# Filler matmuls on TensorE during the waits at the head of the MoE phase (routing, positions, pick)

A Trainium2 kernel in raw Bass, reviewed for correctness before it was run.

## The reference

~~~python
import math
import jax, jax.numpy as jnp
from jax import lax
import numpy as np
D_MODEL = 1024
BATCH = 1
SEQ = 256
DEPTH = 2
DN_ALPHA = (2 * DEPTH) ** 0.25
DN_BETA = (8 * DEPTH) ** -0.25
LN_EPS = 1e-5
CONV_WIDTH = D_MODEL // 2
CONV_GROUPS = 8
CONV_TAPS = 3
LRU_WIDTH = D_MODEL // 2
LRU_HEADS = 8
LRU_HEAD_DIM = LRU_WIDTH // LRU_HEADS
LRU_CONV_TAPS = 4
LRU_C = 8.0
L0_IN_COLS = 3 * CONV_WIDTH + 2 * LRU_WIDTH
N_HEADS = 16
HEAD_DIM = 64
N_KV_GROUPS = 4
HEADS_PER_GROUP = N_HEADS // N_KV_GROUPS
KV_WIDTH = N_KV_GROUPS * HEAD_DIM
CMP_STRIDE = 16
CMP_BLOCK = 2 * CMP_STRIDE
CMP_HIDDEN = 256
SEL_BLOCK = 64
N_SEL = 16
WINDOW = 512
Q_BLOCK = 128
ROPE_THETA = 10000.0
L1_IN_COLS = N_HEADS * HEAD_DIM + 6 * KV_WIDTH + 3 * N_HEADS
FORCE = 1e4
NEG = -1e30
TINY = 1e-30
N_GROUPS = 4
EXPERTS_PER_GROUP = 8
N_EXPERTS = N_GROUPS * EXPERTS_PER_GROUP
TOP_K = 2
EXPERT_FF = 512
MOE_BLOCK = 256
kernel_name = "hybrid_conv_rglru_nsa_hiermoe_deepnorm"
F32 = jnp.float32
def _layernorm(x, g, b):
    xf = x.astype(F32)
    mu = jnp.mean(xf, -1, keepdims=True)
    var = jnp.mean(jnp.square(xf - mu), -1, keepdims=True)
    y = (xf - mu) * lax.rsqrt(var + LN_EPS)
    return (y * g.astype(F32) + b.astype(F32)).astype(x.dtype)
def _causal_dwconv(x, w):
    taps, S = w.shape[0], x.shape[1]
    xp = jnp.pad(x, ((0, 0), (taps - 1, 0), (0, 0)))
    y = xp[:, 0:S] * w[0]
    for k in range(1, taps):
        y = y + xp[:, k:k + S] * w[k]
    return y
def _rglru(xc, w_a, b_a, w_x, b_x, lam):
    Bn, S, C = xc.shape
    xh = xc.reshape(Bn, S, LRU_HEADS, LRU_HEAD_DIM)
    r = jax.nn.sigmoid((jnp.einsum('bshi,hij->bshj', xh, w_a).reshape(Bn, S, C) + b_a).astype(F32))
    i = jax.nn.sigmoid((jnp.einsum('bshi,hij->bshj', xh, w_x).reshape(Bn, S, C) + b_x).astype(F32))
    log_a = -LRU_C * r * jax.nn.softplus(-lam.astype(F32))
    a = jnp.exp(log_a)
    mult = jnp.sqrt(jnp.maximum(-jnp.expm1(2.0 * log_a), 0.0))
    u = mult * i * xc.astype(F32)
    def comb(left, right):
        a1, b1 = left
        a2, b2 = right
        return a1 * a2, a2 * b1 + b2
    _, h = lax.associative_scan(comb, (a, u), axis=1)
    return h.astype(xc.dtype)
def _even_mixer(x, w_in, conv_w, lru_conv_w, lru_conv_b, w_a, b_a, w_x, b_x, lam, w_out):
    z = x @ w_in
    W = CONV_WIDTH
    bg, cg, hc, gate, xl = jnp.split(z, [W, 2 * W, 3 * W, 3 * W + LRU_WIDTH], axis=-1)
    y_conv = bg * _causal_dwconv(cg * hc, conv_w)
    xc = _causal_dwconv(xl, lru_conv_w) + lru_conv_b
    y_lru = _rglru(xc, w_a, b_a, w_x, b_x, lam) * jax.nn.gelu(gate)
    return jnp.concatenate([y_conv, y_lru], axis=-1) @ w_out
def _rope(x, cos, sin):
    xf = x.astype(F32)
    x1, x2 = jnp.split(xf, 2, axis=-1)
    c = cos[None, :, None, :]
    s = sin[None, :, None, :]
    return jnp.concatenate([x1 * c - x2 * s, x2 * c + x1 * s], axis=-1).astype(x.dtype)
def _masked_softmax(s, mask):
    s = jnp.where(mask, s, NEG)
    s = s - jnp.max(s, axis=-1, keepdims=True)
    p = jnp.exp(s) * mask
    return p / jnp.maximum(jnp.sum(p, axis=-1, keepdims=True), TINY)
def _compress(k, pe, w1, w2):
    Bn, S, G, dk = k.shape
    ch = k.reshape(Bn, S // CMP_STRIDE, CMP_STRIDE, G, dk)
    blocks = jnp.concatenate([ch[:, :-1], ch[:, 1:]], axis=2)
    blocks = blocks + pe[None, None, :, None, :]
    flat = blocks.transpose(0, 1, 3, 2, 4).reshape(Bn, blocks.shape[1], G, CMP_BLOCK * dk)
    return jax.nn.gelu(flat @ w1) @ w2
def _nsa_mixer(x, w_in, cmp_k_pe, cmp_k_w1, cmp_k_w2, cmp_v_pe, cmp_v_w1, cmp_v_w2, w_out):
    Bn, S, _ = x.shape
    G, R, dk = N_KV_GROUPS, HEADS_PER_GROUP, HEAD_DIM
    z = x @ w_in
    qd = N_HEADS * HEAD_DIM
    cuts = [qd + j * KV_WIDTH for j in range(7)]
    q, kc, vc, ks, vs, kw, vw, gl = jnp.split(z, cuts, axis=-1)
    q = q.reshape(Bn, S, N_HEADS, dk)
    kc, vc, ks, vs, kw, vw = [t.reshape(Bn, S, G, dk) for t in (kc, vc, ks, vs, kw, vw)]
    pos = jnp.arange(S, dtype=F32)
    inv = ROPE_THETA ** (-jnp.arange(0, dk, 2, dtype=F32) / dk)
    ang = pos[:, None] * inv[None, :]
    cos, sin = jnp.cos(ang), jnp.sin(ang)
    q = _rope(q, cos, sin)
    kc = _rope(kc, cos, sin)
    ks = _rope(ks, cos, sin)
    kw = _rope(kw, cos, sin)
    gates = jax.nn.sigmoid(gl.astype(F32)).reshape(Bn, S, G, R, 3)
    kcmp = _compress(kc, cmp_k_pe, cmp_k_w1, cmp_k_w2)
    vcmp = _compress(vc, cmp_v_pe, cmp_v_w1, cmp_v_w2)
    n_cmp = kcmp.shape[1]
    n_slc = S // SEL_BLOCK
    n_top = min(N_SEL, n_slc)
    ksb = ks.reshape(Bn, n_slc, SEL_BLOCK, G, dk).transpose(0, 3, 1, 2, 4)
    vsb = vs.reshape(Bn, n_slc, SEL_BLOCK, G, dk).transpose(0, 3, 1, 2, 4)
    kwp = jnp.pad(kw, ((0, 0), (WINDOW, 0), (0, 0), (0, 0)))
    vwp = jnp.pad(vw, ((0, 0), (WINDOW, 0), (0, 0), (0, 0)))
    c_start = jnp.arange(n_cmp) * CMP_STRIDE
    j_idx = jnp.arange(n_slc)
    j_start = j_idx * SEL_BLOCK
    overlap = ((c_start[:, None] < j_start[None, :] + SEL_BLOCK)
               & (c_start[:, None] + CMP_BLOCK > j_start[None, :])).astype(F32)
    scale = HEAD_DIM ** -0.5
    bidx = jnp.arange(Bn)[:, None, None, None]
    gidx = jnp.arange(G)[None, :, None, None]
    def block(qi):
        qs = qi * Q_BLOCK
        t = qs + jnp.arange(Q_BLOCK)
        qb = lax.dynamic_slice_in_dim(q, qs, Q_BLOCK, 1).reshape(Bn, Q_BLOCK, G, R, dk)
        gb = lax.dynamic_slice_in_dim(gates, qs, Q_BLOCK, 1)
        s_c = jnp.einsum('bqgrd,bcgd->bgrqc', qb, kcmp).astype(F32) * scale
        m_c = (c_start + CMP_BLOCK - 1)[None, :] <= t[:, None]
        p_c = _masked_softmax(s_c, m_c)
        o_c = jnp.einsum('bgrqc,bcgd->bqgrd', p_c.astype(x.dtype), vcmp)
        imp = jnp.einsum('bgrqc,cj->bgqj', p_c, overlap)
        bt = t // SEL_BLOCK
        forced = ((j_idx[None, :] == 0) | (j_idx[None, :] == bt[:, None])
                  | (j_idx[None, :] == bt[:, None] - 1))
        future = j_idx[None, :] > bt[:, None]
        imp = jnp.where(forced, FORCE, jnp.where(future, -FORCE, imp))
        _, sel = lax.top_k(imp, n_top)
        ksel = ksb[bidx, gidx, sel]
        vsel = vsb[bidx, gidx, sel]
        s_s = jnp.einsum('bqgrd,bgqnkd->bgrqnk', qb, ksel).astype(F32) * scale
        kpos = sel[..., None] * SEL_BLOCK + jnp.arange(SEL_BLOCK)
        m_s = (kpos <= t[None, None, :, None, None]).reshape(Bn, G, 1, Q_BLOCK, n_top * SEL_BLOCK)
        p_s = _masked_softmax(s_s.reshape(Bn, G, R, Q_BLOCK, n_top * SEL_BLOCK), m_s)
        p_s = p_s.reshape(Bn, G, R, Q_BLOCK, n_top, SEL_BLOCK).astype(x.dtype)
        o_s = jnp.einsum('bgrqnk,bgqnkd->bqgrd', p_s, vsel)
        kwb = lax.dynamic_slice_in_dim(kwp, qs, WINDOW + Q_BLOCK, 1)
        vwb = lax.dynamic_slice_in_dim(vwp, qs, WINDOW + Q_BLOCK, 1)
        wpos = qs - WINDOW + jnp.arange(WINDOW + Q_BLOCK)
        m_w = ((wpos[None, :] <= t[:, None]) & (wpos[None, :] > t[:, None] - WINDOW)
               & (wpos[None, :] >= 0))
        s_w = jnp.einsum('bqgrd,bkgd->bgrqk', qb, kwb).astype(F32) * scale
        p_w = _masked_softmax(s_w, m_w).astype(x.dtype)
        o_w = jnp.einsum('bgrqk,bkgd->bqgrd', p_w, vwb)
        o = gb[..., 0:1] * o_c + gb[..., 1:2] * o_s + gb[..., 2:3] * o_w
        return o.astype(x.dtype).reshape(Bn, Q_BLOCK, N_HEADS * dk)
    out = lax.map(block, jnp.arange(S // Q_BLOCK))
    out = out.transpose(1, 0, 2, 3).reshape(Bn, S, N_HEADS * dk)
    return out @ w_out
def _hier_moe(x, w_rg, b_rg, w_re, b_re, w_gate, w_up, w_down):
    Bn, S, D = x.shape
    T = Bn * S
    xf = x.reshape(T, D)
    tok_ar = jnp.arange(T)
    lg = (xf @ w_rg).astype(F32) + b_rg.astype(F32)
    pg = jax.nn.softmax(lg, axis=-1)
    g_star = jnp.argmax(lg, axis=-1)
    p_grp = pg[tok_ar, g_star][:, None]
    le = ((xf @ w_re).astype(F32) + b_re.astype(F32)).reshape(T, N_GROUPS, EXPERTS_PER_GROUP)
    pe = jax.nn.softmax(le[tok_ar, g_star], axis=-1)
    v, idx = lax.top_k(pe, TOP_K)
    w = p_grp * v / jnp.sum(v, axis=-1, keepdims=True)
    e = g_star[:, None] * EXPERTS_PER_GROUP + idx
    A = T * TOP_K
    e_flat = e.reshape(A)
    w_flat = w.reshape(A)
    tok = jnp.repeat(tok_ar, TOP_K)
    order = jnp.argsort(e_flat)
    e_s, tok_s, w_s = e_flat[order], tok[order], w_flat[order]
    counts = jnp.bincount(e_flat, length=N_EXPERTS)
    starts = jnp.cumsum(counts) - counts
    padded = (counts + MOE_BLOCK - 1) // MOE_BLOCK * MOE_BLOCK
    pad_end = jnp.cumsum(padded)
    pad_start = pad_end - padded
    dest = pad_start[e_s] + jnp.arange(A) - starts[e_s]
    n_blocks = -(-A // MOE_BLOCK) + N_EXPERTS
    P = n_blocks * MOE_BLOCK
    xs = jnp.zeros((P, D), x.dtype).at[dest].set(xf[tok_s])
    block_e = jnp.minimum(jnp.searchsorted(pad_end, jnp.arange(n_blocks) * MOE_BLOCK, side='right'),
                          N_EXPERTS - 1)
    def expert_block(args):
        xb, eb = args
        h = jax.nn.silu(xb @ w_gate[eb]) * (xb @ w_up[eb])
        return h @ w_down[eb]
    ys = lax.map(expert_block, (xs.reshape(n_blocks, MOE_BLOCK, D), block_e)).reshape(P, D)
    y = jnp.zeros((T, D), x.dtype).at[tok_s].add(ys[dest] * w_s[:, None].astype(x.dtype))
    return y.reshape(Bn, S, D)
def _moe_params(key, prefix):
    k = jax.random.split(key, 7)
    D = D_MODEL
    return {
        prefix + "router_group_w": jax.random.normal(k[0], (D, N_GROUPS), F32) * D ** -0.5,
        prefix + "router_group_b": jax.random.normal(k[1], (N_GROUPS,), F32) * 0.01,
        prefix + "router_expert_w": jax.random.normal(k[2], (D, N_EXPERTS), F32) * D ** -0.5,
        prefix + "router_expert_b": jax.random.normal(k[3], (N_EXPERTS,), F32) * 0.01,
        prefix + "expert_w_gate": jax.random.normal(k[4], (N_EXPERTS, D, EXPERT_FF), F32) * D ** -0.5,
        prefix + "expert_w_up": jax.random.normal(k[5], (N_EXPERTS, D, EXPERT_FF), F32) * D ** -0.5,
        prefix + "expert_w_down": jax.random.normal(k[6], (N_EXPERTS, EXPERT_FF, D), F32)
        * (EXPERT_FF ** -0.5 * DN_BETA),
    }
def _ln_params(key, prefix):
    k1, k2 = jax.random.split(key)
    return {prefix + "_g": 1.0 + 0.02 * jax.random.normal(k1, (D_MODEL,), F32),
            prefix + "_b": 0.02 * jax.random.normal(k2, (D_MODEL,), F32)}
def setup_inputs(seed: int = 0) -> dict:
    key = jax.random.key(seed)
    ks = jax.random.split(key, 32)
    D = D_MODEL
    p = {}
    p["x"] = jax.random.normal(ks[0], (BATCH, SEQ, D), F32)
    p["l0_w_in"] = jax.random.normal(ks[1], (D, L0_IN_COLS), F32) * D ** -0.5
    p["l0_conv_w"] = jax.random.normal(ks[2], (CONV_TAPS, CONV_WIDTH), F32) * CONV_TAPS ** -0.5
    p["l0_lru_conv_w"] = jax.random.normal(ks[3], (LRU_CONV_TAPS, LRU_WIDTH), F32) * LRU_CONV_TAPS ** -0.5
    p["l0_lru_conv_b"] = jax.random.normal(ks[4], (LRU_WIDTH,), F32) * 0.01
    p["l0_lru_w_a"] = jax.random.normal(ks[5], (LRU_HEADS, LRU_HEAD_DIM, LRU_HEAD_DIM), F32) * LRU_HEAD_DIM ** -0.5
    p["l0_lru_b_a"] = jax.random.normal(ks[6], (LRU_WIDTH,), F32) * 0.01
    p["l0_lru_w_x"] = jax.random.normal(ks[7], (LRU_HEADS, LRU_HEAD_DIM, LRU_HEAD_DIM), F32) * LRU_HEAD_DIM ** -0.5
    p["l0_lru_b_x"] = jax.random.normal(ks[8], (LRU_WIDTH,), F32) * 0.01
    u = jax.random.uniform(ks[9], (LRU_WIDTH,), F32, minval=0.9, maxval=0.999)
    a0 = u ** (1.0 / LRU_C)
    p["l0_lru_lambda"] = jnp.log(a0) - jnp.log1p(-a0)
    p["l0_w_out"] = jax.random.normal(ks[10], (CONV_WIDTH + LRU_WIDTH, D), F32) * (D ** -0.5 * DN_BETA)
    p.update(_ln_params(ks[11], "l0_ln1"))
    p.update(_moe_params(ks[12], "l0_"))
    p.update(_ln_params(ks[13], "l0_ln2"))
    ones_kv = jnp.ones((KV_WIDTH,), F32)
    beta_kv = jnp.full((KV_WIDTH,), DN_BETA, F32)
    col_scale = jnp.concatenate([jnp.ones((N_HEADS * HEAD_DIM,), F32), ones_kv, beta_kv, ones_kv, beta_kv,
                                 ones_kv, beta_kv, jnp.ones((3 * N_HEADS,), F32)])
    p["l1_w_in"] = jax.random.normal(ks[14], (D, L1_IN_COLS), F32) * (D ** -0.5) * col_scale[None, :]
    p["l1_cmp_k_pe"] = jax.random.normal(ks[15], (CMP_BLOCK, HEAD_DIM), F32) * 0.02
    p["l1_cmp_k_w1"] = jax.random.normal(ks[16], (CMP_BLOCK * HEAD_DIM, CMP_HIDDEN), F32) * (CMP_BLOCK * HEAD_DIM) ** -0.5
    p["l1_cmp_k_w2"] = jax.random.normal(ks[17], (CMP_HIDDEN, HEAD_DIM), F32) * CMP_HIDDEN ** -0.5
    p["l1_cmp_v_pe"] = jax.random.normal(ks[18], (CMP_BLOCK, HEAD_DIM), F32) * 0.02
    p["l1_cmp_v_w1"] = jax.random.normal(ks[19], (CMP_BLOCK * HEAD_DIM, CMP_HIDDEN), F32) * (CMP_BLOCK * HEAD_DIM) ** -0.5
    p["l1_cmp_v_w2"] = jax.random.normal(ks[20], (CMP_HIDDEN, HEAD_DIM), F32) * CMP_HIDDEN ** -0.5
    p["l1_w_out"] = jax.random.normal(ks[21], (N_HEADS * HEAD_DIM, D), F32) * (D ** -0.5 * DN_BETA)
    p.update(_ln_params(ks[22], "l1_ln1"))
    p.update(_moe_params(ks[23], "l1_"))
    p.update(_ln_params(ks[24], "l1_ln2"))
    return p
def reference(x,
              l0_w_in, l0_conv_w, l0_lru_conv_w, l0_lru_conv_b, l0_lru_w_a, l0_lru_b_a, l0_lru_w_x,
              l0_lru_b_x, l0_lru_lambda, l0_w_out, l0_ln1_g, l0_ln1_b,
              l0_router_group_w, l0_router_group_b, l0_router_expert_w, l0_router_expert_b,
              l0_expert_w_gate, l0_expert_w_up, l0_expert_w_down, l0_ln2_g, l0_ln2_b,
              l1_w_in, l1_cmp_k_pe, l1_cmp_k_w1, l1_cmp_k_w2, l1_cmp_v_pe, l1_cmp_v_w1, l1_cmp_v_w2,
              l1_w_out, l1_ln1_g, l1_ln1_b,
              l1_router_group_w, l1_router_group_b, l1_router_expert_w, l1_router_expert_b,
              l1_expert_w_gate, l1_expert_w_up, l1_expert_w_down, l1_ln2_g, l1_ln2_b):
    mixers = (
        lambda h: _even_mixer(h, l0_w_in, l0_conv_w, l0_lru_conv_w, l0_lru_conv_b, l0_lru_w_a, l0_lru_b_a,
                              l0_lru_w_x, l0_lru_b_x, l0_lru_lambda, l0_w_out),
        lambda h: _nsa_mixer(h, l1_w_in, l1_cmp_k_pe, l1_cmp_k_w1, l1_cmp_k_w2, l1_cmp_v_pe, l1_cmp_v_w1,
                             l1_cmp_v_w2, l1_w_out),
    )
    norms1 = ((l0_ln1_g, l0_ln1_b), (l1_ln1_g, l1_ln1_b))
    norms2 = ((l0_ln2_g, l0_ln2_b), (l1_ln2_g, l1_ln2_b))
    moes = ((l0_router_group_w, l0_router_group_b, l0_router_expert_w, l0_router_expert_b,
             l0_expert_w_gate, l0_expert_w_up, l0_expert_w_down),
            (l1_router_group_w, l1_router_group_b, l1_router_expert_w, l1_router_expert_b,
             l1_expert_w_gate, l1_expert_w_up, l1_expert_w_down))
    for layer in range(DEPTH):
        x = _layernorm(DN_ALPHA * x + mixers[layer](x), *norms1[layer])
        x = _layernorm(DN_ALPHA * x + _hier_moe(x, *moes[layer]), *norms2[layer])
    return x
_drawn_inputs = setup_inputs
def setup_inputs(seed=0):
    import zlib
    import numpy as np
    out = dict(_drawn_inputs(seed))
    spreads = {}
    factors = {'l0_lru_conv_b': 7.359,
     'l0_lru_b_a': 64.0,
     'l0_lru_b_x': 64.0,
     'l0_router_group_b': 8.0,
     'l0_router_expert_b': 25.598,
     'l1_cmp_k_pe': 31.119,
     'l1_cmp_k_w1': 5.682,
     'l1_cmp_k_w2': 4.39,
     'l1_cmp_v_pe': 23.327,
     'l1_router_group_b': 64.0,
     'l1_router_expert_b': 31.259,
     'l1_ln2_g': 8.158,
     'l1_ln2_b': 7.805,
     'l0_ln2_g': 2.708}
    for name, (base, spread) in spreads.items():
        noise = np.random.default_rng([zlib.crc32(name.encode()), seed]).standard_normal(out[name].shape)
        drawn = base * np.exp(spread * noise) if base else spread * noise
        out[name] = __import__('jax').numpy.asarray(drawn.astype(out[name].dtype))
    for name, factor in factors.items():
        out[name] = (out[name] * factor).astype(out[name].dtype)
    return out
~~~

## The kernel before

This version passed the check below.

Parts that the change does not touch are left out, as marked.

~~~python
import concourse.bass as bass
from concourse import mybir
from contextlib import ExitStack
SEQ, D, FF, NE, NG = 256, 1024, 512, 32, 4
CW = 512
KT = D // 128
NT = SEQ // 128
WIN = 64
NSLOT = 2 * SEQ
NPAD = NSLOT + WIN
NWIN = SEQ // WIN
ALPHA = (2 * 2) ** 0.25
LN_EPS = 1e-5
NH, DK, NKV = 16, 64, 4
NBLK = SEQ // 16 - 1
NB = NBLK + 1
SCALE = DK ** -0.5
TINY = 1e-30
RING = 9
GL = 48
L0_COLS = [4 * CW, 3 * CW, CW, 2 * CW, 0]
L0_UNITS = 7
L1_UNITS = 9
MIX_BASE = [0, L0_UNITS + 3 * NE]
EXP_BASE = [L0_UNITS, L0_UNITS + 3 * NE + L1_UNITS]
L1_COLS = [2, 3, 4, 0, 1]
C_ID, C_UP, C_ONE, C_CAUS, C_IOTA, C_EPS, C_ROW, C_ALPHA = 0, 128, 256, 384, 512, 1024, 1025, 1026
N_CONST = 1154
A_ROPE, A_CMPA, A_CMPM, A_OWN, N_ATT = 0, 128, 160, 192, 200
P_CONV, P_LCONV, P_LCB, P_BA, P_BX, P_LAM = 0, 12, 28, 32, 36, 40
N_PARAM = 44
def program(nc, a, out):
    f32, i32, u32 = mybir.dt.float32, mybir.dt.int32, mybir.dt.uint32
    ALU, ACT, AX = mybir.AluOpType, mybir.ActivationFunctionType, mybir.AxisListType
    ctx = ExitStack()
    with ctx:
        def sb(name, shape, dt=f32):
            return ctx.enter_context(nc.sbuf_tensor(name, shape, dt))
        def sem(name):
            return ctx.enter_context(nc.semaphore(name))
# ... lines 41 to 60 left out
        bank = [ctx.enter_context(nc.psum_tensor(f"bank{i}", [128, 512], f32)) for i in range(8)]
        def w_(lo, n, parts=128, p0=0):
            return work[p0:p0 + parts, lo:lo + n]
        ident, upper, ones = cst[:, C_ID:C_ID + 128], cst[:, C_UP:C_UP + 128], cst[:, C_ONE:C_ONE + 128]
        causal, iota = cst[:, C_CAUS:C_CAUS + 128], cst[:, C_IOTA:C_IOTA + 512]
        catt = w_(12320, N_ATT)
# ... lines 67 to 118 left out
        P = w_(10752, 1536).rearrange("p (n s) -> p n s", n=3)
# ... lines 120 to 122 left out
        GB = [2048, 9600]
        S = {n: sem(n) for n in (
# ... lines 125 to 137 left out
        UNITS = 24
# ... lines 139 to 143 left out
        BLOCK_END = [3, 7, 15, 23]
        PT = [ring[:, (MIX_BASE[1] + 5 + i) % RING, :] for i in range(2)]
        GATHER = [0, 1, 7, 2, 3, 0, 1, 7]
# ... lines 147 to 169 left out
        def _(sp):
# ... lines 171 to 175 left out
            def expert_srcs(L, e):
# ... lines 177 to 179 left out
                return [w[bass.ds(e, 1)].rearrange("o (k p) c -> p (o k) c", p=128) for w in (g, u, d)]
            sp.dma_start(ident, a["consts"][:, C_ID:C_ID + 128]).then_inc(S["ident_loaded"], 16)
            sp.dma_start(x_tok[:, :, :], a["x"][0].rearrange("(t p) d -> p t d", p=128)).then_inc(S["x_loaded"], 16)
            for L in range(2):
# ... lines 184 to 222 left out
                                             (S["pv_done"], 4) if m < 7 else (S["resid_ps"], 8 + m - 4)))
                        load(n, src)
                def expert_loads(e, r):
                    for k, src in enumerate(expert_srcs(L, e)):
                        used = ("gu_done", "gu_done", "down_done")[k]
                        sp.wait_ge(S[used], NE * L + e - 2)
                        load(EXP_BASE[L] + 3 * r + k, src)
                with sp.Fori(0, 9) as i:
                    for r in range(3):
                        e = sp.snap(i * 3 + 3 + r)
                        expert_loads(e, r)
                for e in (30, 31):
                    expert_loads(e, e % 3)
                sp.wait_ge(S["offs_ready"], L + 1)
                most = sp.value_load(mxi[0:1, 0:1], min_val=0, max_val=SEQ)
                with sp.If(most > WIN):
                    v = ovf[L]
                    sp.wait_ge(S["down_done"], NE * L + NE - 1)
                    def again(e):
                        srcs = expert_srcs(L, e)
                        if not (type(e) is int and e == 0):
                            sp.wait_ge(v["down"], e * (NWIN - 1))
                        for k, src in enumerate(srcs):
                            dst = ring[:, slot_of(EXP_BASE[L] + k), :].rearrange("p (k c) -> p k c", k=src.shape[1])
                            sp.dma_start(dst, src).then_inc(v[("gate_in", "up_in", "down_in")[k]], 16)
                    again(0)
                    with sp.Fori(1, NE) as e:
                        again(sp.snap(e + 0))
                    sp.wait_ge(v["down"], NE * (NWIN - 1))
            for t in range(NT):
                for h in range(2):
                    sp.wait_ge(S[("x_half", "x_ready")[h]], 6 + t + 1)
                    cs = slice(512 * h, 512 * h + 512)
                    sp.dma_start(out[0, 128 * t:128 * (t + 1), cs], x_tok[:, t, cs]).then_inc(S["out_done"], 16)
            sp.wait_ge(S["out_done"], 64)
        @block.gpsimd
        def _(pool):
            pool.memset(xl[:, :, 0:3], 0.0).then_inc(S["pads_zeroed"], 1)
            pool.memset(cghc[:, :, 0:2], 0.0).then_inc(S["pads_zeroed"], 1)
            def bcast(src, n):
                return src.rearrange("(o n) -> o n", o=1).to_broadcast([128, n])
            def load_gb(L, which):
                g, b = gb_view(L, which)
                k = f"l{L}_ln{which + 1}"
                pool.dma_start(g, bcast(a[k + "_g"], D)).then_inc(S[("gb1_loaded", "gb2_loaded")[which]], 16)
                pool.dma_start(b, bcast(a[k + "_b"], D)).then_inc(S[("gb1_loaded", "gb2_loaded")[which]], 16)
            for L in range(2):
                if L == 1:
                    pool.wait_ge(S["x_ready"], 4)
                    pool.dma_start(glw, a["l1_w_in"][:, 2560:2608].rearrange("(k p) c -> p k c", p=128)).then_inc(S["l1small_loaded"], 16)
                    for u in range(2):
                        pool.dma_start(w2k[:, :, 64 * u:64 * u + 64], a["l1_cmp_k_w2"].rearrange("(m p) c -> p m c", p=128)).then_inc(S["l1small_loaded"], 16)
                    pool.dma_start(w2v, a["l1_cmp_v_w2"].rearrange("(m p) c -> p m c", p=128)).then_inc(S["l1small_loaded"], 16)
                    pool.dma_start(pe_, a["pe"]).then_inc(S["l1small_loaded"], 16)
                    pool.dma_start(catt, a["att_consts"]).then_inc(S["l1small_loaded"], 16)
                    pool.wait_ge(S["ct_ps"], 4)
                    for n in range(2):
                        pool.memset(blk[n][:, :, :, NBLK], 0.0).then_inc(S["blk_zeroed"], 1)
                    pool.wait_ge(S["blk_ready"], 2)
                    pool.memset(kcbd, 0.0).then_inc(S["kc_zeroed"], 1)
                    pool.wait_ge(S["z1_done"], 10)
                    pool.wait_ge(S["kc_zeroed"], 1)
                    for u in range(2):
                        if u:
                            pool.wait_ge(S["kpad_zeroed"], 1)
                        pool.memset(kpad[64 - 64 * u:128 - 64 * u, :, u], 0.0).then_inc(S["kpad_zeroed"], 1)
                    pool.wait_ge(S["kpad_zeroed"], 2)
                    for n in range(UNITS):
                        k = 4 if n < 8 else 2
                        pool.wait_ge(S["rs_ready"], n + 1)
                        pv = P[:, n % 3, :].rearrange("p (k s) -> p k s", k=k)
                        pool.tensor_tensor(pv, pv, arec[:, n % 3, 0:k].unsqueeze(2).to_broadcast([128, k, 512 // k]),
                                           ALU.mult).then_inc(S["p_scaled"], 1)
                if L == 0:
                    pool.wait_ge(S["ylru_ready"], 4)
                else:
                    pool.wait_ge(S["qT_ps"], 4)
                    pool.wait_ge(S["sc_cmp"], 2)
                load_gb(L, 0)
                pool.dma_start(wr, a[f"wr{L}"].rearrange("(k p) n -> p k n", p=128)).then_inc(S["router_loaded"], 16)
                pool.dma_start(rbias[:, :], bcast(a[f"br{L}"], 36)).then_inc(S["rbias_loaded"], 16)
                pool.wait_ge(S["resid_ps"], 8 * L + 4)
                load_gb(L, 1)
                pool.wait_ge(S["x_ready"], 4 * L + 2)
                pool.wait_ge(S["router_ps"], L + 1)
                pool.memset(xsT[:, :, NSLOT:NPAD], 0.0).then_inc(S["pads_zeroed"], 1)
                for h in range(2):
                    pool.wait_ge(*((S["pads_zeroed"], 3 + L) if h == 0 else (S["sel_zeroed"], 2 * L + 1)))
                    pool.memset(sel[h][64 - 64 * h:128 - 64 * h, :], 0.0).then_inc(S["sel_zeroed"], 1)
                pool.wait_ge(S["gather_ps"], 10 * (L + 1))
                pool.wait_ge(S["gather_act"], 5 * (L + 1))
                pool.wait_ge(S["gather_dve"], 5 * (L + 1))
                pool.wait_ge(S["pads_zeroed"], 3 + L)
                pool.wait_ge(S["offs_ready"], L + 1)
                def window(i, s):
                    off = pool.value_load(offi[0:1, bass.ds(i, 1)], min_val=0, max_val=NSLOT)
                    return lambda: pool.tensor_copy(xw, xsT[:, :, bass.ds(off, WIN)]).then_inc(s, 1)
                window(1, S["xw_ready"])()
                with pool.Fori(2, NE) as e:
                    copy = window(e, S["xw_ready"])
                    pool.wait_ge(S["gu_done"], e + NE * L)
                    copy()
                pool.wait_ge(S["gu_done"], NE * (L + 1))
                most = pool.value_load(mxi[0:1, 0:1], min_val=0, max_val=SEQ)
                with pool.If(most > WIN):
                    with pool.Fori(0, NE) as e:
                        for w in range(1, NWIN):
                            window(e + NE * w, ovf[L]["xw"])()
                            pool.wait_ge(ovf[L]["gu"], e * (NWIN - 1) + w)
        @block.tensor
        def _(pe):
            mm, tr = nc.tensor.matmul, nc.tensor.transpose
            def unit(n, k=KT):
                pe.wait_ge(full[slot_of(n)], arrived(n))
                return ring[:, slot_of(n), :].rearrange("p (k c) -> p k c", k=k)
            def transpose_x(t, count):
                for hf in range(2):
                    pe.wait_ge(S[("x_half", "x_ready")[hf]], count)
                    for c in range(4):
                        last = tr(bank[4 + 2 * t + hf][:, 128 * c:128 * c + 128],
                                  x_tok[:, t, 512 * hf + 128 * c:512 * hf + 128 * c + 128], ident)
                    last.then_inc(S["xT_ps"], 1)
            def project_out(L, src, t, h, ks=range(KT)):
                w = unit(MIX_BASE[L] + (5 if L == 0 else 7) + h)
                for k in ks:
                    last = mm(resid(2 * L, t, h), src[t][:, k, :], w[:, k, :], start=(k == 0), stop=(k == KT - 1))
                if ks[-1] == KT - 1:
                    last.then_inc(S["resid_ps"], 1)
            def mixer0():
                pe.wait_ge(S["x_loaded"], 16)
                for t in range(NT):
                    for hf in range(2):
                        for c in range(4):
                            last = tr(bank[2 * t + hf][:, 128 * c:128 * c + 128],
                                      x_tok[:, t, 512 * hf + 128 * c:512 * hf + 128 * c + 128], ident)
                        last.then_inc(S["x0T_ps"], 1)
                pe.wait_ge(S["unit0_half"], 16)
                pe.wait_ge(S["x0T_act"], 2)
                for k in range(KT):
                    if k == 4:
                        pe.wait_ge(S["x0T_dve"], 2)
                        w = unit(0)
                    else:
                        w = ring[:, 0, :].rearrange("p (k c) -> p k c", k=KT)
                    for m in range(4):
                        last = mm(bank[4 + m][:, 0:256], w[:, k, 128 * m:128 * m + 128], xT0[:, k, :], start=(k == 0), stop=(k == KT - 1))
                        if k == KT - 1 and m % 2:
                            last.then_inc(S["z0_done"], 1)
                for u in range(1, 5):
                    w = unit(u)
                    if u >= 3:
                        pe.wait_ge(S["z0_act"], 2 * (u - 1))
                    for m in range(4):
                        for k in range(KT):
                            last = mm(bank[2 * (u % 2) + m // 2][:, 256 * (m % 2):256 * (m % 2) + 256],
                                      w[:, k, 128 * m:128 * m + 128], xT0[:, k, :], start=(k == 0), stop=(k == KT - 1))
                        if m % 2:
                            last.then_inc(S["z0_done"], 1)
                    if u == 1:
                        pe.wait_ge(S["wbd_loaded"], 16)
                        pe.wait_ge(S["xc_ready"], 4)
                        for g in range(8):
                            last = mm(bank[4 + g // 2][:, 256 * (g % 2):256 * (g % 2) + 256], wbd[:, g, :], xc[:, g % 4, :],
                                      start=True, stop=True)
                            if g % 2:
                                last.then_inc(S["gate_ps"], 1)
                pe.wait_ge(S["ylru_ready"], 4)
                pe.wait_ge(S["z0_dve"], 4)
                for t in range(NT):
                    for h in range(2):
                        if t and h:
                            transpose_x(0, 1)
                        project_out(0, [yT[:, :, 128 * u:128 * u + 128] for u in range(NT)], t, h)
            def mixer1():
                for t in range(NT):
                    transpose_x(t, 3 + t)
                pe.wait_ge(S["xT_evac"], 4 * 2)
                def project_in(c, t):
                    w = unit(MIX_BASE[1] + c)
                    if c >= 2:
                        pe.wait_ge(S["z1_evac"], 2 * (c - 2) + t + 1)
                    for k in range(KT):
                        last = mm(bank[2 * (c % 2) + t][:, :], xT1[:, k, 128 * t:128 * t + 128], w[:, k, :],
                                  start=(k == 0), stop=(k == KT - 1))
                    last.then_inc(S["z1_done"], 1)
                def turn_c(n):
                    for t in range(NT):
                        if n == 0:
                            pe.wait_ge(S["kdup_done"], t + 1)
                            pe.wait_ge(S["z1_evac"], t + 1)
                        else:
                            pe.wait_ge(S["ct_evac"], t + 1)
                        for g in range(NKV):
                            last = tr(bank[5 + t][:, 128 * g:128 * g + 128], kd[:, n, t].rearrange("p g u d -> p g (u d)")[:, g, :], ident)
                        last.then_inc(S["ct_ps"], 1)
                def turn_q(t, x, b):
                    for j in range(4):
                        last = tr(bank[b][:, 128 * j:128 * j + 128], qz[:, t, x, j].rearrange("p u d -> p (u d)"), ident)
                    last.then_inc(S["qT_ps"], 1)
                project_in(0, 0)
                project_in(0, 1)
                project_in(1, 0)
                project_in(1, 1)
                pe.wait_ge(S["l1small_loaded"], 96)
                for k in range(KT):
                    last = mm(bank[4][0:GL, 0:SEQ], glw[:, k, :], xT1[:, k, :], start=(k == 0), stop=(k == KT - 1))
                last.then_inc(S["gl_done"], 1)
                turn_c(0)
                project_in(2, 0)
                pe.wait_ge(S["gT_ready"], 1)
                for t in range(NT):
                    last = tr(bank[4][:, 256 + 64 * t:256 + 64 * t + GL], gT[:, 128 * t:128 * t + 128], ident[0:GL, 0:GL])
                last.then_inc(S["gl_done"], 1)
                project_in(2, 1)
                turn_c(1)
                project_in(3, 0)
                project_in(3, 1)
                for b in range(2):
                    pe.wait_ge(S["ct_evac"], 4)
                    pe.wait_ge(S["z1_rope"], 4 + 2 * b)
                    for x in range(2):
                        for t in range(NT):
                            last = tr(bank[5 + b][:, 256 * x + 128 * t:256 * x + 128 * t + 128], krot[:, b, t, x], ident)
                    last.then_inc(S["kT_ps"], 1)
                project_in(4, 0)
                project_in(4, 1)
                w1 = [unit(MIX_BASE[1] + 5 + n, 16) for n in range(2)]
                pe.wait_ge(S["blk_ready"], 2)
                for k in range(16):
                    for n in range(2):
                        last = mm(bank[7][64 * n:64 * n + 64, 0:256], blk[n][:, k].rearrange("p g b -> p (g b)"), w1[n][:, k, :],
                                  start=(k == 0), stop=(k == 15))
                last.then_inc(S["cmp1_done"], 1)
                for t in range(NT):
                    pe.wait_ge(S["z1_rope"], 7 + t)
                    turn_q(t, 0, 2 + t)
                pe.wait_ge(S["cmp1_gelu"], 1)
                for m in range(2):
                    last = tr(bank[7][:, 256 + 128 * m:384 + 128 * m], hc[:, 128 * m:128 * m + 128], ident)
                last.then_inc(S["hc_ps"], 1)
                def compress():
                    pe.wait_ge(S["hc_evac"], 3)
                    pe.wait_ge(S["kpad_ready"], 2)
                    for m in range(2):
                        mm(bank[5][:, 0:64], w2k[:, m, :], hk[:, m, :], start=(m == 0), stop=(m == 1))
                    for x in range(2):
                        for m in range(2):
                            last = mm(bank[5][:, 64 + 64 * x:128 + 64 * x], hx[:, m, x, :], w2v[:, m, :], start=(m == 0), stop=(m == 1))
                    last.then_inc(S["cmp2_done"], 1)
                def scores(n):
                    t, x, j, us = unit_of(n)
                    N = 512 // len(us)
                    if n == 0:
                        pe.wait_ge(S["z1_evac"], 10)
                        pe.wait_ge(S["kpad_ready"], 4)
                        pe.wait_ge(S["qT_evac"], 2)
                    if n == 4:
                        pe.wait_ge(S["qT_evac"], 4)
                    if n >= 3:
                        pe.wait_ge(S["p_exp"], n - 2)
                    for i, u in enumerate(us):
                        last = mm(bank[n % 3][:, N * i:N * i + N], qT[:, t, x, j], kpad[:, x, u, :, 0:128 * (t + 1)], start=True, stop=True)
                    last.then_inc(S["sc_done"], 1)
                def turn(n):
                    if n >= 2:
                        pe.wait_ge(S["pt_evac"], n - 1)
                    if n < 2:
                        pe.wait_ge(S["qT_evac"], 4)
                    pe.wait_ge(S["p_scaled"], n + 1)
                    for i in range(4):
                        last = tr(bank[3 + n % 2][:, 128 * i:128 * i + 128], P[:, n % 3, 128 * i:128 * i + 128], ident)
                    last.then_inc(S["pt_ps"], 1)
                def values(B):
                    t, x = B // 2, B % 2
                    pe.wait_ge(S["pt_evac"], BLOCK_END[B] + 1)
                    if B == 0:
                        pe.wait_ge(S["vbd_ready"], 2)
                        pe.wait_ge(S["kc_evac"], 2)
                    if B >= 2:
                        pe.wait_ge(S["o_evac"], B - 1)
                    ob = bank[5 + x]
                    if t == 0:
                        pt = PT[x][:, 0:2048].rearrange("p (j u b q) -> p u b j q", j=4, u=2, b=2)
                    else:
                        pt = PT[x].rearrange("p (j u b q) -> p u b j q", j=4, u=2, b=4)
                    parts = 2 * (t + 1)
                    def add(i, first=False, end=False):
                        for u in range(2):
                            last = mm(ob[64 * u:64 * u + 64, :], vv[:, i % (t + 1), i // (t + 1), 2 * x + u, :], pt[:, u, i],
                                      start=first, stop=end)
                        return last
                    for i in range(parts - 1):
                        add(i, first=(i == 0))
                    if B == 0:
                        pe.wait_ge(S["pcT_evac"], 1)
                    for j in range(4):
                        for u in range(2):
                            mm(ob[64 * u:64 * u + 64, 128 * j:128 * j + 128], vbd[:, x, 2 * j + u, :], pcT[:, t, x, :], start=False, stop=False)
                    add(parts - 1, end=True).then_inc(S["pv_done"], 1)
                scores(0)
                scores(1)
                scores(2)
                compress()
                for t in range(NT):
                    pe.wait_ge(S["z1_rope"], 9 + t)
                    if t == 0:
                        pe.wait_ge(S["gl_evac"], 4)
                    else:
                        pe.wait_ge(S["qT_evac"], 2)
                    turn_q(t, 1, 4 - t)
                def scores_c(t):
                    pe.wait_ge(S["qT_evac"], 3 + t)
                    pe.wait_ge(S["kc_evac"], 2)
                    for x in range(2):
                        for j in range(4):
                            lo = 32 * (8 * t + 4 * x + j)
                            last = mm(bank[7][:, lo:lo + 32], qT[:, t, x, j], kcbd[:, x].rearrange("p u c -> p (u c)"), start=True, stop=True)
                    last.then_inc(S["sc_cmp"], 1)
                for n in range(UNITS):
                    if n + 3 < UNITS:
                        scores(n + 3)
                    if n == 0:
                        scores_c(0)
                    turn(n)
                    if n == 1:
                        scores_c(1)
                    if n == 4:
                        pe.wait_ge(S["pc_ready"], 1)
                        for t in range(NT):
                            for x in range(2):
                                last = tr(bank[7][:, 256 * t + 128 * x:256 * t + 128 * x + 128],
                                          pc[:, t, 8 * x:8 * x + 8].rearrange("p h c -> p (h c)"), ident)
                        last.then_inc(S["pcT_ps"], 1)
                    if n == 5:
                        values(0)
                    if n > 5 and n - 1 in BLOCK_END:
                        values(BLOCK_END.index(n - 1))
                    if n >= UNITS - 4:
                        pe.wait_ge(S["o_evac"], 2)
                        m = n - (UNITS - 4)
                        project_out(1, oT, 0, 0, range(2 * m, 2 * m + 2))
                values(3)
                project_out(1, oT, 0, 1)
                pe.wait_ge(S["o_evac"], 4)
                project_out(1, oT, 1, 0)
                transpose_x(0, 5)
                project_out(1, oT, 1, 1)
            def moe(L):
                for t in range(NT):
                    if t:
                        transpose_x(t, 4 * L + t + 1)
                    pe.wait_ge(S["router_loaded"], 16 * (L + 1))
                    pe.wait_ge(S["xT_evac"], 4 * (2 * L) + 2 * t + 2)
                    for k in range(KT):
                        last = mm(bank[0][:, 64 * t:64 * t + 36], moe_xT[:, k, 128 * t:128 * t + 128], wr[:, k, :],
                                  start=(k == 0), stop=(k == KT - 1))
                last.then_inc(S["router_ps"], 1)
                am = rt[:, 256:320].rearrange("p (t e) -> p t e", t=NT)
                pe.wait_ge(S["assign_ready"], L + 1)
                mm(bank[1][:, 0:64], upper, am.rearrange("p t e -> p (t e)"), start=True, stop=False)
                mm(bank[1][:, 32:64], ones, am[:, 0, :], start=False, stop=True)
                mm(bank[1][:, 64:96], ones, am[:, 0, :], start=True, stop=False)
                mm(bank[1][:, 64:96], ones, am[:, 1, :], start=False, stop=True).then_inc(S["pos_ps"], 1)
                pe.wait_ge(S["pick_ready"], 2 * L + 1)
                for c in range(KT):
                    for t in range(NT):
                        last = mm(bank[2 + c // 4][:, 128 * (c % 4):128 * (c % 4) + 128], x_tok[:, t, 128 * c:128 * c + 128],
                                  pick[:, t, 0:128], start=(t == 0), stop=(t == NT - 1))
                    if c % 4 == 3:
                        last.then_inc(S["gather_ps"], 1)
                def gather(c):
                    for t in range(NT):
                        last = mm(bank[GATHER[c]][:, 0:384], x_tok[:, t, 128 * c:128 * c + 128], pick[:, t, 128:512],
                                  start=(t == 0), stop=(t == NT - 1))
                    last.then_inc(S["gather_ps"], 1)
                pe.wait_ge(S["pick_ready"], 2 * L + 2)
                gather(0)
                gather(1)
                def gate_up(wg, wu, s, window=xw):
                    for k in range(KT):
                        mm(bank[4][0:64, :], window[:, k, :], wg[:, k, :], start=(k == 0), stop=(k == KT - 1))
                        last = mm(bank[4][64:128, :], window[:, k, :], wu[:, k, :], start=(k == 0), stop=(k == KT - 1))
                    last.then_inc(s, 1)
                def turn(s):
                    for c in range(4):
                        last = tr(bank[5][:, 128 * c:128 * c + 128], gu[:, 128 * c:128 * c + 128], ident)
                    last.then_inc(s, 1)
                def down(wd, hin, s):
                    for k in range(4):
                        mm(bank[6][0:64, :], hin[:, k, :], wd[:, k, 0:512], start=(k == 0), stop=(k == 3))
                        last = mm(bank[6][64:128, :], hin[:, k, :], wd[:, k, 512:1024], start=(k == 0), stop=(k == 3))
                    last.then_inc(s, 1)
                def scatter(s, end=False, extra=False):
                    for t in range(NT):
                        for h in range(2):
                            last = mm(bank[2 * t + h][:, :], sel[h][:, 128 * t:128 * t + 128], yw, start=False, stop=end,
                                      skip_group_check=extra)
                            if end:
                                last.then_inc(S["resid_ps"], 1)
                    if not end:
                        last.then_inc(s, 1)
                def arrive(n0, i, k):
                    pe.wait_ge(full[slot_of(n0)], i * 16 + arrived(n0))
                    return ring[:, slot_of(n0), :].rearrange("p (k c) -> p k c", k=k)
                def expert_in(e, r, i):
                    pe.wait_ge(S["xw_ready"], e + (NE - 1) * L)
                    wg, wu = [arrive(EXP_BASE[L] + 3 * r + k, i, KT) for k in range(2)]
                    gate_up(wg, wu, S["gu_done"])
                def expert_turn(e):
                    pe.wait_ge(S["gu_evac"], e + (NE * L + 1))
                    turn(S["turn_done"])
                def expert_down(e, r, i):
                    pe.wait_ge(S["h_ready"], e + (NE * L + 1))
                    down(arrive(EXP_BASE[L] + 3 * r + 2, i, 4), hT, S["down_done"])
                def expert_out(e, end=False):
                    pe.wait_ge(S["y_evac"], e + (NE * L + 1))
                    pe.wait_ge(S["sel_ready"], e + (NE * L + 1))
                    scatter(S["sc_out"], end)
                pe.wait_ge(S["gather_act"], 5 * L + 1)
                pe.wait_ge(S["gather_dve"], 5 * L + 1)
                gate_up(arrive(EXP_BASE[L], 0, KT), arrive(EXP_BASE[L] + 1, 0, KT), S["gu_done"], xsT[:, :, 0:WIN])
                gather(2)
                gather(3)
                expert_turn(0)
                gather(4)
                pe.wait_ge(S["gather_act"], 5 * L + 2)
                gather(5)
                expert_down(0, 0, 0)
                pe.wait_ge(S["gather_dve"], 5 * L + 2)
                gather(6)
                pe.wait_ge(S["gather_act"], 5 * L + 3)
                gather(7)
                pe.wait_ge(S["gather_dve"], 5 * L + 3)
                pe.wait_ge(S["gather_act"], 5 * L + 4)
                for n in range(2):
                    for c in range(2):
                        for t in range(NT):
                            last = mm(bank[2 + n][:, 256 * c + 128 * t:256 * c + 128 * t + 128],
                                      slotw[:, n, c, t:t + 1].to_broadcast([128, 128]), ident, start=True, stop=True)
                    last.then_inc(S["rows_ps"], 1)
                def alpha_x(t):
                    for h in range(2):
                        mm(bank[2 * t + h][:, :], alpha, x_tok[:, t, 512 * h:512 * h + 512], start=True, stop=False)
                pe.wait_ge(S["gather_dve"], 5 * L + 4)
                pe.wait_ge(S["gather_act"], 5 * (L + 1))
                alpha_x(0)
                expert_in(1, 1, 0)
                expert_turn(1)
                pe.wait_ge(S["rows_evac"], 2 * (L + 1))
                alpha_x(1)
                expert_down(1, 1, 0)
                expert_in(2, 2, 0)
                expert_out(0)
                expert_turn(2)
                expert_out(1)
                with pe.Fori(0, 9) as i:
                    for r in range(3, 6):
                        expert_in(i * 3 + r, r, i)
                        expert_down(i * 3 + (r - 1), r - 1, i)
                        expert_turn(i * 3 + r)
                        expert_out(i * 3 + (r - 1))
                expert_in(30, 30, 0)
                expert_down(29, 29, 0)
                expert_turn(30)
                expert_out(29)
                expert_down(30, 30, 0)
                expert_in(31, 31, 0)
                expert_turn(31)
                expert_out(30)
                pe.wait_ge(S["h_ready"], NE * (L + 1))
                most = pe.value_load(mxi[0:1, 0:1], min_val=0, max_val=SEQ)
                with pe.If(most > WIN):
                    v = ovf[L]
                    wg, wu = [ring[:, slot_of(EXP_BASE[L] + k), :].rearrange("p (k c) -> p k c", k=KT) for k in range(2)]
                    wd = ring[:, slot_of(EXP_BASE[L] + 2), :].rearrange("p (k c) -> p k c", k=4)
                    with pe.Fori(0, NE) as e:
                        for n in ("gate_in", "up_in", "down_in"):
                            pe.wait_ge(v[n], e * 16 + 16)
                        for w in range(1, NWIN):
# ... lines 702 to 709 left out
                            pe.wait_ge(v["sel"], 2 * c)
                            scatter(v["out"], extra=True)
                expert_down(31, 31, 0)
                expert_out(31, end=True)
            pe.wait_ge(S["ident_loaded"], 16)
            mixer0()
# ... lines 716 to 720 left out
        def _(act):
# ... lines 722 to 769 left out
            def mixer1():
# ... lines 771 to 832 left out
                def exps(n):
                    k = 4 if n < 8 else 2
                    W = 512 // k
# ... lines 836 to 944 left out
        def _(dve):
# ... lines 946 to 1191 left out
            def moe(L):
# ... lines 1193 to 1334 left out
                with dve.Fori(1, NE - 1) as e:
                    expert(e)
                expert(NE - 1, last=True)
                most = dve.value_load(mxi[0:1, 0:1], min_val=0, max_val=SEQ)
                with dve.If(most > WIN):
# ... lines 1340 to 1386 left out
def kernel(**inputs):
# ... lines 1388 to 1417 left out
    aps = {k: nc.dram_tensor("in_" + k, v.shape, mybir.dt.from_np(v.dtype), kind="ExternalInput").ap()
           for k, v in arrays.items()}
    out = nc.dram_tensor("out", (1, SEQ, D), mybir.dt.float32, kind="ExternalOutput").ap()
# ... lines 1421 to 1424 left out
~~~

## The change

The change adds a helper, `keep_clock(n)`, that issues n identity-by-identity matmuls into a PSUM bank whose result nobody uses. It is called three times at the head of `moe`: before the second transpose, after the router product and after the position product. TensorE otherwise idles there while other engines normalise, route and build the pick matrices. Keeping the array busy should hold its clock at the full rate, so that the gather and expert matmuls that follow start warm.

~~~diff
--- before.py
+++ after.py
@@ -334,8 +334,11 @@
             mm, tr = nc.tensor.matmul, nc.tensor.transpose
             def unit(n, k=KT):
                 pe.wait_ge(full[slot_of(n)], arrived(n))
                 return ring[:, slot_of(n), :].rearrange("p (k c) -> p k c", k=k)
+            def keep_clock(n):
+                for _ in range(n):
+                    mm(bank[3][:, 0:128], ident, ident, start=True, stop=True)
             def transpose_x(t, count):
                 for hf in range(2):
                     pe.wait_ge(S[("x_half", "x_ready")[hf]], count)
                     for c in range(4):
@@ -569,21 +572,24 @@
                 project_out(1, oT, 1, 1)
             def moe(L):
                 for t in range(NT):
                     if t:
+                        keep_clock(10)
                         transpose_x(t, 4 * L + t + 1)
                     pe.wait_ge(S["router_loaded"], 16 * (L + 1))
                     pe.wait_ge(S["xT_evac"], 4 * (2 * L) + 2 * t + 2)
                     for k in range(KT):
                         last = mm(bank[0][:, 64 * t:64 * t + 36], moe_xT[:, k, 128 * t:128 * t + 128], wr[:, k, :],
                                   start=(k == 0), stop=(k == KT - 1))
                 last.then_inc(S["router_ps"], 1)
+                keep_clock(16)
                 am = rt[:, 256:320].rearrange("p (t e) -> p t e", t=NT)
                 pe.wait_ge(S["assign_ready"], L + 1)
                 mm(bank[1][:, 0:64], upper, am.rearrange("p t e -> p (t e)"), start=True, stop=False)
                 mm(bank[1][:, 32:64], ones, am[:, 0, :], start=False, stop=True)
                 mm(bank[1][:, 64:96], ones, am[:, 0, :], start=True, stop=False)
                 mm(bank[1][:, 64:96], ones, am[:, 1, :], start=False, stop=True).then_inc(S["pos_ps"], 1)
+                keep_clock(12)
                 pe.wait_ge(S["pick_ready"], 2 * L + 1)
                 for c in range(KT):
                     for t in range(NT):
                         last = mm(bank[2 + c // 4][:, 128 * (c % 4):128 * (c % 4) + 128], x_tok[:, t, 128 * c:128 * c + 128],
~~~

## The check

The check is the build for the chip, then a run in the instruction-level simulator with its race detector on. The run must end, and the outputs must be finite and agree with the reference within bounds. The ways it can end:

A. it passes
B. a data race: two accesses to the same memory (SBUF, PSUM or DRAM) that nothing orders, a PSUM bank conflict among them
C. a semaphore race: a wait that different increments can meet, or an increment or clear that is not ordered with a wait and can change what the wait sees
D. deadlock or hang: instructions wait on each other for ever, whether the build finds the cycle, the simulator stops, or the run times out
E. NaN or inf turns up in an output or on the way
F. wrong values: finite, but they differ from the reference by more than the check allows
G. a read of memory that was never written or still holds another tile's data, or an access out of bounds
H. the build refuses the kernel: no space, an operand or instruction that the hardware rules do not allow, or a check of the builder such as low-precision accumulation
I. the chip stops the program with an error

## The review, before the run

The change adds writes to one place, `bank[3][:, 0:128]`, and reads of `ident`. It adds no semaphore increment and no wait. The question is whether every earlier reader of bank 3 has finished at each of the three call sites.

**Operands.** `ident` is loaded once, TensorE waits on `ident_loaded` before `mixer0()`, and nothing shown rewrites it. Shapes are 128x128 by 128x128 in f32 with 128 output columns, inside one bank. Each filler has `start=True, stop=True`, so no group stays open. Safe.

**Third call, `keep_clock(12)`.** It follows the position matmuls, which write bank 1 only. The next user of bank 3 is the first gather, `bank[2 + c // 4]`, on the same engine, in order and with `start=True`. Filler values are overwritten before `gather_ps` lets anyone read. Safe.

**Second call, `keep_clock(16)`.** By then TensorE has passed `transpose_x(1, 4 * L + 2)`, which waits for both `x_half` and `x_ready` at 4L+2. The normalisation of both token tiles is therefore complete, and its PSUM input has been consumed. Safe.

**First call, `keep_clock(10)` before `transpose_x(t, 4 * L + t + 1)`.** The filler sits in front of the waits inside `transpose_x`. Since the last mixer matmul, TensorE has passed only two waits inside `moe`:
- `router_loaded` at 16(L+1);
- `xT_evac` at 8L+2, which covers the transposed tile 0.

Neither says that tile 1's residual has been read out of PSUM.

**Where tile 1's residual lives.** The body of `resid(n, t, h)` is not shown, but the visible code narrows it.
- After the experts, `scatter` and `alpha_x` use `bank[2 * t + h]`, and transposes use `bank[4 + 2 * t + hf]`. Residuals in 0–3 beside transposes in 4–7 is the evident plan.
- In layer 0, `project_out` waits for `z0_dve` 4, consistent with reusing banks 0–3.
- In layer 1, `resid(2, 0, 0)` is accumulated at n = 20..23. Banks 0–2 then hold scores 21–23, 3–4 hold turns and 5–6 hold values, so that piece must sit in bank 7.
- In layer 1, tile 1 cannot use 4 or 5, because `transpose_x(0, 5)` writes them between its two halves. Bank 0 is unlikely because router tile 0 writes it early, and bank 7 is taken. Banks 1, 2, 3 and 6 remain, and the ordinary formula gives 2 and 3.

With that formula, `project_out(L, ..., 1, 1)` finishes in bank 3 and raises `resid_ps`. VectorE or ScalarE then reads bank 3 for the second layernorm tile. TensorE meanwhile runs eight narrow router matmuls and goes straight into ten writes to columns 0–127 of the same bank. No edge runs from that read to these writes. The Trainium skill's PSUM page says that such an overlap on one bank and quadrant is a collision that hardware does not arbitrate. The residual could also be replaced by identity data.

**What would close it.** Either `resid` keeps tile 1 out of bank 3 in both layers, or the engine that raises `xT_evac` for tile 0 reads tile 1's residual first in its program order, or it first waits for an increment that covers that read. None of these is visible. The old code needed no such protection, since its first write to bank 3 in `moe` came after `pick_ready`.

**Other checks.**
- Counts: `router_ps` and `pos_ps` stay attached to the real matmuls, and `last` is not disturbed because the helper has its own scope. Safe.
- Deadlock: the filler waits on nothing. Safe.
- Numerics: filler products are finite and never read as a result, unless they land on the residual.
- Build: ordinary f32 matmuls like many others here. Safe.

Least trust: the first filler call, in front of the tile 1 `x_half`/`x_ready` waits.

Chances: A 36%, B 56%, C 1%, D 1%, E 1%, F 4%, G 0.5%, H 0.5%, I 0%.

Forecast: B

## The result

The version failed with a data race.

~~~text
PsumBankConflict: PSUM bank conflict (core 0): DVE READ(bank3) and the earlier PE WRITE(bank3) both use PSUM bank 3, partitions 0-31, and nothing orders them: the earlier instruction is PE instruction #234 and engine DVE is only synchronized with PE instructions through #224. Two engines may not access one 2048-byte PSUM bank within the same 32-partition quadrant at the same time, reads included and whether or not their bytes overlap (here partitions 0-127 on PE and 0-127 on DVE): the bank is one single-ported RAM per partition and the hardware does not arbitrate. On trn2 the NEFF runs to completion and NRT reports TRAINIUM_NC_ERROR_TYPE_PSUM_COLLISION (NRT_EXEC_COMPLETED_WITH_ERR, code 1004), a colliding read can return corrupted data and a colliding Activation or DVE write is mostly dropped; measured for every pairing of a PE write, an Activation read or write and a DVE read or write in one block, clean across quadrants and across banks. Order the two with a semaphore wait, or put them on different banks. (neuron-cc's scheduler fences such pairs, in a pass concourse does not run; Tile serializes the accesses to each PSUM bank.)
Prior Instruction I-963 :  PE Matmult out=[dt.float32@bank3_set:[[512, 128], [1, 128]]] in=[dt.float32@cst_set:[[1154, 128], [1, 128]], dt.float32@cst_set:[[1154, 128], [1, 128]]] start_tensor_calc=True stop_tensor_calc=True tile_size=(128, 128) tile_position=(0, 0) 
Current Instruction I-3517 : DVE TensorScalarPtr wait:S[resid_ps]>=4 out=[dt.float32@x_tok_set+1536:[[2048, 128], [1, 512]]] in=[dt.float32@x_tok_set+1536:[[2048, 128], [1, 512]], 1.4142135623730951, dt.float32@bank3_set:[[512, 128], [1, 512]]] op0=AluOpType.mult reverse0=False op1=AluOpType.add reverse1=False apply_transpose=False is_tensor_scalar_addr=False is_scalar_tensor_tensor=True is_tensor_tensor_scan=False negate_second_output=False  update:S[dve_step]++1
~~~

## The repair

A later version passed the same check. Against the failing version:

~~~diff
--- before.py
+++ after.py
@@ -331,19 +331,19 @@
                             pool.wait_ge(ovf[L]["gu"], e * (NWIN - 1) + w)
         @block.tensor
         def _(pe):
             mm, tr = nc.tensor.matmul, nc.tensor.transpose
             def unit(n, k=KT):
                 pe.wait_ge(full[slot_of(n)], arrived(n))
                 return ring[:, slot_of(n), :].rearrange("p (k c) -> p k c", k=k)
             def keep_clock(n):
                 for _ in range(n):
-                    mm(bank[3][:, 0:128], ident, ident, start=True, stop=True)
+                    mm(bank[6][:, 0:128], ident, ident, start=True, stop=True)
             def transpose_x(t, count):
                 for hf in range(2):
                     pe.wait_ge(S[("x_half", "x_ready")[hf]], count)
                     for c in range(4):
                         last = tr(bank[4 + 2 * t + hf][:, 128 * c:128 * c + 128],
                                   x_tok[:, t, 512 * hf + 128 * c:512 * hf + 128 * c + 128], ident)
                     last.then_inc(S["xT_ps"], 1)
             def project_out(L, src, t, h, ks=range(KT)):
                 w = unit(MIX_BASE[L] + (5 if L == 0 else 7) + h)
~~~

## Why

The message names both sides. The reader is the DVE instruction that waits for `S[resid_ps]>=4` and reads all 512 columns of bank 3. It writes `x_tok_set+1536`. One row of `x_tok` holds 2048 values, two token tiles of 1024, so offset 1536 is tile 1, second half. The factor 1.414… is `ALPHA`. This is the residual add of tile 1, half 1, in layer 0, since `resid_ps` reaches 4 at the fourth `project_out` of `mixer0`.

The writer is a PE matmul into bank 3, 128 columns, with both operands from `cst` and both start and stop set. That is the filler line `mm(bank[3][:, 0:128], ident, ident, start=True, stop=True)`.

The call is the first one, `keep_clock(10)` before `transpose_x(t, 4 * L + t + 1)`. In PE program order the sequence is:
1. `project_out` for tile 1, half 1, whose last matmul raises `resid_ps` to 4.
2. `moe(0)` with t = 0: waits for `router_loaded` at 16 and `xT_evac` at 2, then eight router matmuls into bank 0.
3. t = 1: `keep_clock(10)`.
4. Only then `transpose_x(1, 2)`, which waits for `x_half` and `x_ready` at 2.

The DVE wait covers PE instructions through #224, which fits the last residual matmul. The offending write is #234. Between them lie the eight router matmuls. Whether #234 is the first or second filler depends on how separate waits are numbered, which the message does not say.

The `resid_ps` wait makes DVE start after the residual is complete. Nothing makes PE hold the filler until DVE has read it. The two waits PE passes in `moe(0)` before the filler concern the router weights and the evacuated transposes of tile 0. The waits that cover tile 1 come after the filler. Before the change, the first write to bank 3 inside `moe` came after `pick_ready`, so the gap did not matter.

The conflict is more than two accesses in one bank. The message calls the PE write the earlier instruction, and in that order the filler overwrites columns 0 to 127 of a residual that has not been read.

The repair changes one thing: the filler's bank, from 3 to 6. This cures the fault, because the filler no longer touches a live residual. Bank 6 is dead at all three calls:
- At the first call in layer 0, its last visible users were the gate matmuls of `mixer0`, and PE has since waited for `ylru_ready` at 4. In layer 1, its last visible user is `values` with x = 1, and PE has since waited for `o_evac` at 4. After the fillers, `transpose_x(1, ...)` overwrites bank 6 on the same engine, in order.
- At the second and third calls, PE has waited for `xT_evac` at 8L+4, so the tile 1 transposes in banks 6 and 7 have been read out. The next visible write to bank 6 after the fillers is `expert_down(0, 0, 0)`, whose first matmul into each half has `start=True`, also on PE.

The later version passed, so the race detector found no unordered access to bank 6 in either layer of that run.

Some points stay open. The check stopped at the first conflict, so it does not show whether layer 1 had the same one; `resid` is not printed. The second and third fillers were not run alone on bank 3, where the code suggests they were safe. No run measures whether the fillers keep the clock up.

## On a chip

Yes, it could do harm, whenever timing lets a filler reach bank 3 before the read has finished. By the Trainium skill's PSUM page, a TensorE write and a VectorE read of one bank and quadrant at the same time raise an error and can return wrong data. By the code, a filler that merely runs first, without overlapping in time, leaves identity data in place of part of the residual.

## The review in hindsight

The review chose the right letter and named the right call. The deciding step was to ask, at each call site, which waits TensorE had already passed. It found only `router_loaded` and `xT_evac` at 8L+2 in front of the first filler and concluded "No edge runs from that read to these writes."

`resid` was not shown. The review inferred bank 3 for tile 1, half 1 mainly from `scatter` and `alpha_x` using `bank[2 * t + h]`, and the tool's message confirms that for layer 0. It left open whether the engine raising `xT_evac` reads the residual first in its own order. The run closed that question against the change.

Its clearance of the second call rests on `transpose_x(1, ...)` having passed. Its clearance of the third, as written, looks only at the next user of bank 3; the earlier reader is covered by the same waits, which the review did not repeat there. Nothing in the run contradicts either clearance.

## What to carry to other kernels

A matmul whose result nobody wants is still a PSUM write, so the 32-partition quadrants of the bank that it writes need the same proof as any other: every read or write of their earlier contents by another engine must be behind a wait that the writer has already passed, and no accumulation group may be open in them, since a matmul with `start=True` disturbs the group. When work is inserted in front of a wait, list what that wait used to protect, because the new instructions run without it. Prefer a bank whose next use is an overwrite by the same engine and whose last access by another engine is covered by a wait already passed, and check this at every call site of a shared helper.
